# MoE phase: new expert order, three-way token gather, early weight slots in space later used for weight splits, and token norms computed on the logits bank

A Trainium2 kernel in Tile, reviewed for correctness before it was run.

## The reference

~~~python
import jax, jax.numpy as jnp
from jax import lax
import numpy as np
D_MODEL = 1024
BATCH = 1
SEQ = 256
DEPTH = 2
GRID_W = 64
CTX_LEN = 256
D_RNN = D_MODEL
RNN_HEADS = 16
RNN_HEAD_DIM = D_RNN // RNN_HEADS
RNN_CONV_W = 4
RNN_PAD_L = 2
RNN_PAD_R = 1
LRU_C = 8.0
D_CONV = D_MODEL
CONV_W = 31
CONV_PAD = CONV_W // 2
D_FF = 2816
N_EXPERTS = 8
TOP_K = 2
N_BRANCH = 2
N_DENSE = (DEPTH + 1) // 2
N_MOE = DEPTH // 2
EPS = 1e-6
IN_COLS = 2 * D_RNN + 2 * D_CONV + N_BRANCH * D_MODEL
SPLITS = (D_RNN, 2 * D_RNN, 2 * D_RNN + D_CONV, 2 * D_RNN + 2 * D_CONV)
kernel_name = 'hybrid_rglru_conformer_moe_dit'
def _rmsnorm(x, g):
    xf = x.astype(jnp.float32)
    y = xf * lax.rsqrt(jnp.mean(xf * xf, axis=-1, keepdims=True) + EPS)
    return (y * g.astype(jnp.float32)).astype(x.dtype)
def _layernorm(x, g, b):
    xf = x.astype(jnp.float32)
    mu = jnp.mean(xf, axis=-1, keepdims=True)
    var = jnp.mean(jnp.square(xf - mu), axis=-1, keepdims=True)
    y = (xf - mu) * lax.rsqrt(var + EPS) * g.astype(jnp.float32) + b.astype(jnp.float32)
    return y.astype(x.dtype)
def _modulate(h, shift, scale):
    return h * (1 + scale) + shift
def _dwconv_seq(u, w, b, pad_l, pad_r):
    y = lax.conv_general_dilated(u, w[:, None, :].astype(u.dtype), window_strides=(1,),
                                 padding=((pad_l, pad_r),), dimension_numbers=('NWC', 'WIO', 'NWC'),
                                 feature_group_count=u.shape[-1])
    return y + b
def _dwconv_rows(u, w, b):
    bsz, L, C = u.shape
    rows = L // GRID_W
    u4 = u.reshape(bsz, rows, GRID_W, C)
    y = lax.conv_general_dilated(u4, w[:, None, None, :].astype(u.dtype), window_strides=(1, 1),
                                 padding=((CONV_PAD, CONV_PAD), (0, 0)),
                                 dimension_numbers=('NHWC', 'HWIO', 'NHWC'), feature_group_count=C)
    return y.reshape(bsz, L, C) + b
def _lin_scan(a, b, reverse, h0=None):
    def combine(first, second):
        a1, b1 = first
        a2, b2 = second
        return a1 * a2, a2 * b1 + b2
    a_cum, h = lax.associative_scan(combine, (a, b), reverse=reverse, axis=1)
    if h0 is None:
        return h
    return h + a_cum * h0[:, None, :]
def _rglru_dir(uc, wr, br, wi, bi, lam, reverse, h0=None):
    bsz, L, _ = uc.shape
    uh = uc.reshape(bsz, L, RNN_HEADS, RNN_HEAD_DIM)
    r = jax.nn.sigmoid(jnp.einsum('blhi,hij->blhj', uh, wr).reshape(bsz, L, D_RNN) + br)
    gi = jax.nn.sigmoid(jnp.einsum('blhi,hij->blhj', uh, wi).reshape(bsz, L, D_RNN) + bi)
    log_a = -LRU_C * r.astype(jnp.float32) * jax.nn.softplus(-lam.astype(jnp.float32))
    a = jnp.exp(log_a)
    b = jnp.sqrt(-jnp.expm1(2.0 * log_a)) * (gi * uc).astype(jnp.float32)
    return _lin_scan(a, b, reverse, h0)
def _rglru_bidir(u, conv_w, conv_b, wr, br, wi, bi, lam, h0_f=None, h0_b=None):
    uc = _dwconv_seq(u, conv_w, conv_b, RNN_PAD_L, RNN_PAD_R)
    hf = _rglru_dir(uc, wr[0], br[0], wi[0], bi[0], lam[0], False, h0_f)
    hb = _rglru_dir(uc, wr[1], br[1], wi[1], bi[1], lam[1], True, h0_b)
    return hf, hb
def _mixer(h, w_in, rnn_conv_w, rnn_conv_b, wr, br, wi, bi, lam, conv_w, conv_b, ln_g, ln_b,
           w_a, w_b, w_out, on_grid, h0_f=None, h0_b=None):
    z = h @ w_in
    u_rnn, g_rnn, u_glu, g_glu, g_mrg = jnp.split(z, SPLITS, axis=-1)
    hf, hb = _rglru_bidir(u_rnn, rnn_conv_w, rnn_conv_b, wr, br, wi, bi, lam, h0_f, h0_b)
    y_a = ((hf + hb).astype(h.dtype) * jax.nn.gelu(g_rnn)) @ w_a
    v = u_glu * jax.nn.sigmoid(g_glu)
    v = _dwconv_rows(v, conv_w, conv_b) if on_grid else _dwconv_seq(v, conv_w, conv_b, CONV_PAD, CONV_PAD)
    y_b = jax.nn.silu(_layernorm(v, ln_g, ln_b)) @ w_b
    g_a, g_b = jnp.split(jax.nn.sigmoid(g_mrg), N_BRANCH, axis=-1)
    out = (g_a * y_a + g_b * y_b) @ w_out
    return out, hf[:, -1], hb[:, 0]
def _swiglu(h, w1, w3, w2):
    return (jax.nn.silu(h @ w1) * (h @ w3)) @ w2
def _moe(h, router, w1, w3, w2):
    logits = (h @ router).astype(jnp.float32)
    top_v, top_i = lax.top_k(logits, TOP_K)
    weights = jax.nn.softmax(top_v, axis=-1)
    combine = jnp.sum(jax.nn.one_hot(top_i, N_EXPERTS, dtype=jnp.float32) * weights[..., None], axis=-2)
    combine = combine.astype(h.dtype)
    out = jnp.zeros_like(h)
    for e in range(N_EXPERTS):
        out = out + combine[..., e:e + 1] * _swiglu(h, w1[e], w3[e], w2[e])
    return out
def _ffn(h, i, ffn_w1, ffn_w3, ffn_w2, moe_router, moe_w1, moe_w3, moe_w2):
    j = i // 2
    if i % 2 == 0:
        return _swiglu(h, ffn_w1[j], ffn_w3[j], ffn_w2[j])
    return _moe(h, moe_router[j], moe_w1[j], moe_w3[j], moe_w2[j])
def setup_inputs(seed: int = 0) -> dict:
    key = jax.random.key(seed)
    ks = iter(jax.random.split(key, 48))
    D = D_MODEL
    def nrm(shape, scale):
        return scale * jax.random.normal(next(ks), shape, jnp.float32)
    a_init = jax.random.uniform(next(ks), (DEPTH, 2, D_RNN), jnp.float32, 0.9, 0.999)
    return {
        'x': nrm((BATCH, SEQ, D), 1.0),
        'c': nrm((BATCH, D), 1.0),
        'ctx': nrm((BATCH, CTX_LEN, D), 1.0),
        'c_ctx': nrm((D,), 1.0),
        'mod_w': nrm((DEPTH, D, 6 * D), 0.5 * D ** -0.5),
        'mod_b': nrm((DEPTH, 6 * D), 0.02),
        'norm1_g': 1.0 + nrm((DEPTH, D), 0.1),
        'norm2_g': 1.0 + nrm((DEPTH, D), 0.1),
        'w_in': nrm((DEPTH, D, IN_COLS), D ** -0.5),
        'rnn_conv_w': nrm((DEPTH, RNN_CONV_W, D_RNN), RNN_CONV_W ** -0.5),
        'rnn_conv_b': nrm((DEPTH, D_RNN), 0.02),
        'lru_wr': nrm((DEPTH, 2, RNN_HEADS, RNN_HEAD_DIM, RNN_HEAD_DIM), RNN_HEAD_DIM ** -0.5),
        'lru_br': nrm((DEPTH, 2, D_RNN), 0.02),
        'lru_wi': nrm((DEPTH, 2, RNN_HEADS, RNN_HEAD_DIM, RNN_HEAD_DIM), RNN_HEAD_DIM ** -0.5),
        'lru_bi': nrm((DEPTH, 2, D_RNN), 0.02),
        'lru_lam': jnp.log(a_init) - jnp.log1p(-a_init),
        'conv_w': nrm((DEPTH, CONV_W, D_CONV), CONV_W ** -0.5),
        'conv_b': nrm((DEPTH, D_CONV), 0.02),
        'conv_ln_g': 1.0 + nrm((DEPTH, D_CONV), 0.1),
        'conv_ln_b': nrm((DEPTH, D_CONV), 0.02),
        'w_branch_a': nrm((DEPTH, D_RNN, D), D_RNN ** -0.5),
        'w_branch_b': nrm((DEPTH, D_CONV, D), D_CONV ** -0.5),
        'w_out': nrm((DEPTH, D, D), D ** -0.5),
        'ffn_w1': nrm((N_DENSE, D, D_FF), D ** -0.5),
        'ffn_w3': nrm((N_DENSE, D, D_FF), D ** -0.5),
        'ffn_w2': nrm((N_DENSE, D_FF, D), D_FF ** -0.5),
        'moe_router': nrm((N_MOE, D, N_EXPERTS), D ** -0.5),
        'moe_w1': nrm((N_MOE, N_EXPERTS, D, D_FF), D ** -0.5),
        'moe_w3': nrm((N_MOE, N_EXPERTS, D, D_FF), D ** -0.5),
        'moe_w2': nrm((N_MOE, N_EXPERTS, D_FF, D), D_FF ** -0.5),
        'final_g': 1.0 + nrm((D,), 0.1),
    }
def reference(x, c, ctx, c_ctx, mod_w, mod_b, norm1_g, norm2_g, w_in, rnn_conv_w, rnn_conv_b,
              lru_wr, lru_br, lru_wi, lru_bi, lru_lam, conv_w, conv_b, conv_ln_g, conv_ln_b,
              w_branch_a, w_branch_b, w_out, ffn_w1, ffn_w3, ffn_w2, moe_router, moe_w1, moe_w3,
              moe_w2, final_g):
    sc = jax.nn.silu(c)
    scc = jax.nn.silu(c_ctx)
    for i in range(DEPTH):
        last = i == DEPTH - 1
        mod_x = jnp.split((sc @ mod_w[i] + mod_b[i])[:, None, :], 6, axis=-1)
        mod_c = jnp.split((scc @ mod_w[i] + mod_b[i])[None, None, :], 6, axis=-1)
        lru = (lru_wr[i], lru_br[i], lru_wi[i], lru_bi[i], lru_lam[i])
        mix_p = (w_in[i], rnn_conv_w[i], rnn_conv_b[i], *lru, conv_w[i], conv_b[i], conv_ln_g[i],
                 conv_ln_b[i], w_branch_a[i], w_branch_b[i], w_out[i])
        hc = _modulate(_rmsnorm(ctx, norm1_g[i]), mod_c[0], mod_c[1])
        if last:
            hf_c, hb_c = _rglru_bidir(hc @ w_in[i][:, :D_RNN], rnn_conv_w[i], rnn_conv_b[i], *lru)
            s_f, s_b = hf_c[:, -1], hb_c[:, 0]
        else:
            out_c, s_f, s_b = _mixer(hc, *mix_p, False)
            ctx = ctx + mod_c[2] * out_c
            hc2 = _modulate(_rmsnorm(ctx, norm2_g[i]), mod_c[3], mod_c[4])
            ctx = ctx + mod_c[5] * _ffn(hc2, i, ffn_w1, ffn_w3, ffn_w2, moe_router, moe_w1, moe_w3, moe_w2)
        hx = _modulate(_rmsnorm(x, norm1_g[i]), mod_x[0], mod_x[1])
        out_x, _, _ = _mixer(hx, *mix_p, True, s_f, s_b)
        x = x + mod_x[2] * out_x
        hx2 = _modulate(_rmsnorm(x, norm2_g[i]), mod_x[3], mod_x[4])
        x = x + mod_x[5] * _ffn(hx2, i, ffn_w1, ffn_w3, ffn_w2, moe_router, moe_w1, moe_w3, moe_w2)
    return _rmsnorm(x, final_g)
_drawn_inputs = setup_inputs
def setup_inputs(seed=0):
    import zlib
    import numpy as np
    out = dict(_drawn_inputs(seed))
    spreads = {}
    factors = {'rnn_conv_b': 2.771,
     'lru_br': 54.753,
     'lru_bi': 31.991,
     'conv_b': 2.939,
     'conv_ln_g': 3.029,
     'conv_ln_b': 8.0,
     'ctx': 2.94}
    for name, (base, spread) in spreads.items():
        noise = np.random.default_rng([zlib.crc32(name.encode()), seed]).standard_normal(out[name].shape)
        drawn = base * np.exp(spread * noise) if base else spread * noise
        out[name] = __import__('jax').numpy.asarray(drawn.astype(out[name].dtype))
    for name, factor in factors.items():
        out[name] = (out[name] * factor).astype(out[name].dtype)
    return out
~~~

## The kernel before

This version passed the check below.

Parts that the change does not touch are left out, as marked.

~~~python
from contextlib import ExitStack, contextmanager
import concourse.bass as bass
import concourse.tile as tile
from concourse import mybir
F32 = mybir.dt.float32
F32R = mybir.dt.float32r
I32 = mybir.dt.int32
AF = mybir.ActivationFunctionType
ALU = mybir.AluOpType
AX = mybir.AxisListType
P = 128
D = 1024
KD = D // P
T = 512
TC = 256
FF = 2816
NF = FF // P
NE = 8
DEPTH = 2
EPS = 1e-6
CONVW = 31
GRID = 64
PIECE = 1024
CH = 4 * PIECE
CAP = 128
MCH = 2 * PIECE
NMC = NF // 2
NMS = NE * NMC
NJ = 3 * NMC
HALF = P // 2
SEQ = (0, 1, 4, 2, 5, 3, 6, 7)
BIG = (1, 2, 3)
CAPS = tuple(CAP if p in BIG else HALF for p in range(NE))
SEQ2 = (0, NE, 1, 2, 3, 4, 5, 6, 7)
BIG2 = (0, NE, 1, 2, 3)
HIGH = 200
WHEN0 = {4: (0, 1, -1), 5: (2,), 6: (3, -1), 7: (4,), 8: (5, -1), 9: (6,), 10: (7, -1)}
WHEN1 = {4: (-1,), 5: (2,), 6: (3,), 8: (-1,), 9: (4,), 10: (5,), 12: (-1,), 13: (6,), 14: (7,), 15: (-1,)}
LAG1 = (0, 0)
SCW = 38
RINGA, RINGB, XB = 9, 5, 1
def _moe_order(seq):
    order, n = [], len(seq) * NMC
    for m in range(n + 1):
        if m < n:
            order += [(seq[m // NMC], m % NMC * 3 + q) for q in range(2)]
        if m:
            order.append((seq[(m - 1) // NMC], (m - 1) % NMC * 3 + 2))
    return order
MOE_ORDER = _moe_order(SEQ) + _moe_order(SEQ2)
def _vec_layout():
# ... lines 52 to 56 left out
    for name, w in (("n1", 8), ("mb", 48)):
        for i in range(DEPTH):
            add((name, i), w)
    for name, w in (("sel", 8), ("eps", 2), ("id", P), ("om", P), ("o1", P), ("s32", P)):
        add(name, w)
    first = n
# ... lines 63 to 104 left out
NG = NF // 2
PLAN = _stream_plan()
class Trunk:
    def __init__(self, ctx, tc, wd, wm, wv, sr, xt, vec, out, dbg=None, stop=None):
        self.tc, self.nc = tc, tc.nc
        self.wv, self.sr = wv, sr
# ... lines 111 to 128 left out
    def order(self, ins, before):
        self.tc.add_manual_dep(ins, before, mybir.DependencyInfo(
            mybir.DependencyClass.NoSync, mybir.DependencyReason.DATA), reason="order")
    def chunk(self, what, pool=None, parts=1):
        assert PLAN[self.ci] == what, (PLAN[self.ci], what)
        t = (pool or self.raw).tile([P, CH], F32, tag="raw", name="raw")
# ... lines 135 to 170 left out
    def mod_rows(self):
# ... lines 172 to 184 left out
        for b in range(nb):
# ... lines 186 to 189 left out
            acc = self.small.tile([P, 2, 2], F32, tag="acc", name="acc")
# ... lines 191 to 198 left out
    def split(self, src):
        hi = self.hl.tile([P, PIECE], F32R, tag="wh", name="wh")
        lo = self.hl.tile([P, PIECE], F32R, tag="wl", name="wl")
# ... lines 202 to 209 left out
    def later(self, delta):
# ... lines 211 to 213 left out
        self.tc.cur_priority = p
    def act_f(self, out, in_, func, **kw):
        ins = self.nc.scalar.activation(out, in_, func, **kw).ins
        if self.last_act is not None:
            self.order(ins, self.last_act)
        self.last_act = ins.name
    def preload(self, func):
        t = self.small.tile([P, 2], F32, tag="pre", name="pre")
        self.act_f(t, self.v("eps", 0, 2), func)
    def ps(self, name="ps"):
        return self.psum.tile([P, 512], F32, tag="ps", name=name)
    def warm(self, n, cols=TC):
        ps = self.ps("pwarm")
        for _ in range(n):
# ... lines 228 to 230 left out
    def mm(self, w, a, c0, c1, out=None):
# ... lines 232 to 239 left out
        return o
    def colsum(self, get, n, tag):
        nc = self.nc
        ps = self.ps("pcol")
# ... lines 244 to 250 left out
    def square(self, tiles, c0, c1, tag):
        def get(k):
            sq = self.t2(tag, "sq")
            if isinstance(tiles[k], tuple):
# ... lines 255 to 271 left out
    def rstd_cols(self, ev, n, rs=None):
# ... lines 273 to 278 left out
        rs = self.small.tile([P, 4], F32, tag="rs", name="rs") if rs is None else rs
# ... lines 280 to 282 left out
        return rs
    def spread(self, rs, n, tag):
        nc = self.nc
        dg = self.t2(tag, "dg")
# ... lines 287 to 295 left out
    def norm_steps(self, i, X, c0, c1, gs, sec, outs, lag=0):
# ... lines 297 to 303 left out
        self.modulate(i, X, c0, c1, gs, sec, outs, r, range(KD))
    def modulate(self, i, X, c0, c1, gs, sec, outs, r, ks):
        nc = self.nc
        for k in ks:
# ... lines 308 to 325 left out
    def mod_chunk(self, i, q, pool=None, got=None):
# ... lines 327 to 341 left out
        ev = self.small.tile([P, 512], F32, tag="ev", name="ev", bufs=1)
# ... lines 343 to 362 left out
    def gains(self, i, key, sec, k0=0, n=KD, gs=None):
        if gs is None:
            gs = self.small.tile([P, KD, 2], F32, tag="gs", name="gs", bufs=4)
# ... lines 366 to 369 left out
    def begin(self, X, hx, m0):
        nc = self.nc
        gs = self.small.tile([P, KD, 2], F32, tag="gs", name="gs", bufs=4)
# ... lines 373 to 391 left out
        def take(j, part=None):
            src = raw[:, j * PIECE:(j + 1) * PIECE]
            if part == 0:
                t = [self.hl.tile([P, PIECE], F32R, tag=nm, name=nm) for nm in ("wh", "wl")]
                w.append([[x[:, h * 512:(h + 1) * 512] for h in range(2)] for x in t])
                self.one = t, nc.scalar.activation(t[0], src, AF.Copy).ins.name
            elif part == 1:
                hi, lo = self.one[0]
                ins = nc.vector.tensor_tensor(lo, src, hi.bitcast(F32), op=ALU.subtract).ins
                self.order(ins, self.made[1])
                self.first = self.one[1], ins.name
            elif j < 3:
                w.append([[t[:, h * 512:(h + 1) * 512] for h in range(2)] for t in self.split(src)])
            else:
# ... lines 406 to 410 left out
        g = [steps(q) for q in range(4)]
        self.warm(7, 512)
        ev = self.colsum(self.square2(X), T, "g")
        self.warm(1)
        rs = self.rstd_cols(ev, T)
        m = self.mod_chunk(0, 0, got=m0)
        next(m)
        r = self.spread(rs, T, "g")
        next(m, None)
        self.warm(2)
        self.last_pe, self.wz = None, self.vec[:, VO["id"]:VO["id"] + 512]
        raw = self.chunk(tuple(what), parts=2)
        take(0, 0)
        next(g[0], None)
        for j in range(1, 4):
            take(j)
# ... lines 427 to 440 left out
    def lru_consts(self):
        nc, sm = self.nc, self.small
        cneg = sm.tile([P, DEPTH, 16], F32, tag="cneg", name="cneg", bufs=1)
        cpos = sm.tile([P, DEPTH, 16], F32, tag="cpos", name="cpos", bufs=1)
        cneg2 = sm.tile([P, DEPTH, 16], F32, tag="cneg2", name="cneg2", bufs=1)
        y = sm.tile([P, DEPTH, 16], F32, tag="ly", name="ly", bufs=1)
        a = sm.tile([P, DEPTH, 16], F32, tag="la", name="la", bufs=1)
        e = sm.tile([P, DEPTH, 16], F32, tag="le", name="le", bufs=1)
        d = sm.tile([P, DEPTH, 16], F32, tag="ld", name="ld", bufs=1)
        s2 = sm.tile([P, DEPTH, 16], F32, tag="ls2", name="ls2", bufs=1)
# ... lines 451 to 468 left out
        self.hb = sm.tile([P, DEPTH, 32], F32, tag="hb", name="hb", bufs=1)
# ... lines 470 to 486 left out
    def swap(self, uc):
        us = self.lrup.tile([P, T], F32, tag="us", name="us", bufs=2)
# ... lines 489 to 491 left out
    def gates(self, i, j, uc, us):
        nc = self.nc
        lw = self.lrup.tile([P, 2, P], F32, tag="lw", name="lw")
# ... lines 495 to 591 left out
    def mixer(self, i, X, hx, u=()):
# ... lines 593 to 598 left out
        def lru(j):
# ... lines 600 to 602 left out
            if j % 2:
                todo.append(self.lru_batch(i, rg[-2:]))
        def at(n):
            for q in when.get(n, ()):
                if q < 0:
# ... lines 608 to 693 left out
    def mix_out(self, i, X, m, streams, after=None):
        src = [self.hold(("wo", i, j)) for j in range(8)]
        hg = self.small.tile([P, KD, 2], F32, tag="hg", name="hg")
# ... lines 697 to 788 left out
    def run(self, ctx):
        tc, nc = self.tc, self.nc
        self.cst = ctx.enter_context(tc.tile_pool(name="cst", bufs=1))
        self.vec = self.cst.tile([P, NV], F32, tag="vec", name="vec")
        xs = self.cst.tile([P, KD, TC], F32, tag="xs", name="xs")
        self.small = ctx.enter_context(tc.tile_pool(name="small", bufs=2))
        self.mod = [self.cst.tile([P, 48, 2], F32, tag=f"mod{i}", name=f"mod{i}") for i in range(DEPTH)]
        self.sc = self.cst.tile([P, KD, SCW], F32, tag="sc", name="sc")
# ... lines 797 to 802 left out
        W = dict(reuse_waits="tile")
        tags = {"ya": 16, "g": 16, "cv": 8, "hx": 16, "lt": 2}
        left, right, base = ExitStack(), ExitStack(), ExitStack()
        xc = left.enter_context(tc.tile_pool(name="xc", bufs=1)).tile([P, KD, TC], F32, tag="xc", name="xc")
        X = [(xc[:, k, :], xs[:, k, :]) for k in range(KD)]
        self.psum = base.enter_context(tc.tile_pool(name="psum", bufs=8, space=bass.MemoryType.PSUM))
        self.hl = left.enter_context(tc.tile_pool(name="hl", bufs=4))
        self.raw = left.enter_context(tc.tile_pool(name="raw", bufs=2))
        actr = right.enter_context(tc.tile_pool(name="actr", bufs=1, side="right"))
        self.lrup = right.enter_context(tc.tile_pool(name="lrup", bufs=2, side="right"))
        self.t2 = lambda tag, name, dt=F32: (actl if tag == "ya" else actr).tile(
            [P, 512], dt, tag=tag, name=name, bufs=tags[tag])
        start = tc.tile_pool(name="start", bufs=2)
# ... lines 816 to 825 left out
        actl = left.enter_context(tc.tile_pool(name="actl", bufs=1, **W))
# ... lines 827 to 845 left out
        m = self.mixer(1, X, hx1)
        self.preload(AF.Sqrt)
        right.close()
        self.mrawa = ctx.enter_context(tc.tile_pool(name="mrawa", bufs=RINGA, side="right", **W))
        self.rp = ctx.enter_context(tc.tile_pool(name="rp", bufs=1, side="right", **W))
# ... lines 851 to 854 left out
        def route(s, j):
            if j < 3:
                for _ in range(RINGA // 3):
                    self.mfetch()
            if j:
                self.route_tile(X, j - 1)
        self.mix_out(1, X, m, (1,), route)
        self.route_tile(X, KD - 1)
        assert self.ci == len(PLAN) and not self.bgs
        left.close()
        if self.stop == "m1":
            base.close()
            return
        self.mtok = ctx.enter_context(tc.tile_pool(name="mtok", bufs=1, **W))
        self.mrawb = ctx.enter_context(tc.tile_pool(name="mrawb", bufs=RINGB, **W))
        self.hl = ctx.enter_context(tc.tile_pool(name="mhl", bufs=3, **W))
        self.mp = ctx.enter_context(tc.tile_pool(name="mp", bufs=1, **W))
        self.moe(X)
        base.close()
    def lru_begin(self, i):
        assert PLAN[i] == ("lru", i, 0)
        self.lwd = self.wd[i][:, 0:KD * 2 * P].rearrange("p (j g m) -> p j g m", j=KD, g=2)
    def mfetch(self):
        n = self.mi
        pool = self.mrawa if n % (RINGA + RINGB) < RINGA else self.mrawb
        t = pool.tile([P, MCH], F32, tag="mraw", name="mraw")
        e, j = MOE_ORDER[n]
        if e % NE == 0:
            src = self.wm[j]
        else:
            if e not in self.eids:
                self.eids[e] = self.nc.values_load(
                    self.eid[0:1, e:e + 1], engines=[mybir.EngineType.SP], min_val=0, max_val=NE - 1,
# ... lines 888 to 892 left out
    def mnext(self):
        if not self.mq:
            self.mfetch()
        return self.mq.pop(0)
    def route_begin(self):
        nc = self.nc
        rp = self.rp
        self.t2 = lambda tag, name, dt=F32: rp.tile([P, TC], dt, tag="rt", name=name, bufs=3)
        self.gx = self.gains(1, "n2", 4)
        shift = self.mod[1][:, 24:32, 0]
        rt = self.v("rt", 0, KD * NE).rearrange("p (k e) -> p k e", k=KD)
        rsh = rp.tile([P, KD + 1, NE], F32, tag="rsh", name="rsh")
        nc.vector.tensor_tensor(rsh[:, 0:KD], rt, shift.unsqueeze(2).to_broadcast([P, KD, NE]), op=ALU.mult)
        nc.vector.tensor_reduce(rsh[:, KD], rsh[:, 0:KD].rearrange("p k e -> p e k"), axis=AX.X, op=ALU.add)
        yield 1
        pr = self.ps("pshr")
        one = self.v("o1", 0, P)
        nc.tensor.matmul(pr[:, 0:NE], one, rsh[:, KD], start=True, stop=True)
        self.shr = rp.tile([P, NE], F32, tag="shr", name="shr")
        nc.vector.tensor_copy(self.shr, pr[:, 0:NE])
        self.srow = rp.tile([P, D], F32, tag="srow", name="srow")
        yield 1
        for hf in range(2):
            psr = self.ps("psr")
            for q in range(4):
                k = hf * 4 + q
                dg = self.t2("rt", "sdg")[:, 0:P]
                nc.vector.tensor_scalar(dg, self.v("id", 0, P), shift[:, k:k + 1], None, op0=ALU.mult)
                nc.tensor.matmul(psr[:, q * P:(q + 1) * P], one, dg, start=True, stop=True)
                if q % 2:
                    yield 1
            nc.vector.tensor_copy(self.srow[:, hf * 512:(hf + 1) * 512], psr)
    def route_tile(self, X, k):
        nc = self.nc
        if self.ptok is None:
            self.ptok = [[self.ps("ptok") for hf in range(2)] for tt in range(2)]
            self.pssq = self.ps("pssq")
            self.plog = self.ps("plog")
        rt = self.v("rt", 0, KD * NE).rearrange("p (k e) -> p k e", k=KD)
        xg, xs = X[k]
        nc.scalar.activation(xg, xs, AF.Copy, scale=self.gx[:, k, 0:1])
        sq = self.t2("rt", "sq")
        nc.scalar.activation(sq, xs, AF.Square)
        g = k % 4
        for tt in range(2):
            xt = xg[:, tt * P:(tt + 1) * P]
            nc.tensor.transpose(self.ptok[tt][k // 4][:, g * P:(g + 1) * P], xt, self.v("id", 0, P))
            nc.tensor.matmul(self.plog[:, (tt * KD + k) * NE:(tt * KD + k + 1) * NE], xt, rt[:, k, :], start=True,
                             stop=True)
        nc.tensor.matmul(self.pssq[32 * g:32 * g + 32, 0:TC], self.v("om", 0, 32), sq, start=(k < 4), stop=(k >= 4),
                         tile_position=(0, 32 * g))
    def route_end(self):
        nc, mp = self.nc, self.mp
        ev = self.t2("rt", "cev")
        nc.scalar.copy(ev, self.pssq[:, 0:TC])
        rs = self.rstd_cols(ev, TC)
        self.warm(6)
        rt_t = lambda nm, shape: mp.tile(shape, F32, tag=nm, name=nm)
        self.L = L = rt_t("L", [P, 2, NE])
        nc.vector.tensor_reduce(L, self.plog[:, 0:2 * KD * NE].rearrange("p (t k e) -> p t e k", t=2, k=KD),
                                axis=AX.X, op=ALU.add)
        for tt in range(2):
            nc.vector.scalar_tensor_tensor(L[:, tt, :], L[:, tt, :], rs[:, tt:tt + 1], self.shr, op0=ALU.mult,
                                           op1=ALU.add)
        G, E = rt_t("G", [P, 2, NE, NE]), rt_t("E", [P, 2, NE, NE])
# ... lines 958 to 964 left out
        nc.vector.tensor_tensor(G, G, E, op=ALU.add)
        rank = rt_t("rank", [P, 2, NE])
        self.sel = sel = rt_t("sel", [P, 2, NE])
        nc.vector.tensor_reduce(rank, G, axis=AX.X, op=ALU.add)
        chosen = nc.vector.tensor_scalar(sel, rank, 1.5, None, op0=ALU.is_lt).ins.name
        pp = self.ps("ppos")
        self.pv = pv = pp[:, 0:3 * NE].rearrange("p (t e) -> p t e", t=3)
        tri, one = self.v("tri", 0, P), self.v("o1", 0, P)
        nc.tensor.matmul(pv[:, 0, :], tri, sel[:, 0, :], start=True, stop=True)
# ... lines 974 to 976 left out
        self.tok = [tuple(self.mtok.tile([P, D], F32R, tag=nm, name=nm, bufs=2) for nm in ("tkh", "tkl"))
                    for tt in range(2)]
        t = [mp.tile([P, D], F32, tag=nm, name="tk") for nm in ("yh", "yl")]
# ... lines 980 to 996 left out
    def gather_lead(self, t):
        nc = self.nc
        xes = self.mp.tile([P, KD, HALF], F32, tag="xes", name="xes", bufs=2)
        for h in range(4):
            ps = self.ps("pgat")
            for q in range(2):
                k = 2 * h + q
                for tt in range(2):
                    ins = nc.tensor.matmul(ps[:, q * HALF:(q + 1) * HALF], t[tt][:, k * P:(k + 1) * P],
                                           self.oh[0][tt][:, 0:HALF], start=(tt == 0), stop=(tt == 1)).ins
            nc.scalar.activation(xes[:, 2 * h:2 * h + 2, :], ps[:, 0:P].rearrange("p (k m) -> p k m", k=2), AF.Copy)
        return xes
    def token_split(self, t, last):
        nc = self.nc
        for tt, (hi, lo) in enumerate(self.tok):
            for hf in range(2):
                cs = slice(hf * 512, (hf + 1) * 512)
                nc.scalar.activation(hi[:, cs], t[tt][:, cs], AF.Copy)
                ins = nc.vector.tensor_tensor(lo[:, cs], t[tt][:, cs], hi[:, cs].bitcast(F32), op=ALU.subtract).ins
                self.order(ins, last)
    def route_sort(self):
        nc, mp = self.nc, self.mp
        pv, sel = self.pv, self.sel
        rt_t = lambda nm, shape: mp.tile(shape, F32, tag=nm, name=nm)
        one = self.v("o1", 0, P)
        nc.tensor.matmul(pv[:, 2, :], one, sel[:, 0, :], start=True, stop=False)
        nc.tensor.matmul(pv[:, 2, :], one, sel[:, 1, :], start=False, stop=True)
        cnt, led, rank = (rt_t(nm, [P, NE]) for nm in ("cnt", "led", "crank"))
        nc.vector.tensor_copy(cnt, pv[:, 2, :])
        nc.vector.tensor_tensor(led, cnt, self.v("lead", 0, NE), op=ALU.add)
        G, E = rt_t("G2", [P, NE, NE]), rt_t("E2", [P, NE, NE])
        sq = [P, NE, NE]
        other, own = led.unsqueeze(1).to_broadcast(sq), led.unsqueeze(2).to_broadcast(sq)
        nc.vector.tensor_tensor(G, other, own, op=ALU.is_gt)
        nc.vector.tensor_tensor(E, other, own, op=ALU.is_equal)
        nc.vector.tensor_tensor(E, E, self.v("lt", 0, NE * NE).rearrange("p (a b) -> p a b", a=NE), op=ALU.mult)
        nc.vector.tensor_tensor(G, G, E, op=ALU.add)
        nc.vector.tensor_reduce(rank, G, axis=AX.X, op=ALU.add)
        io = self.v("iota", 0, NE)
        self.perm = perm = rt_t("perm", sq)
        nc.vector.tensor_tensor(perm, rank.unsqueeze(1).to_broadcast(sq), io.unsqueeze(2).to_broadcast(sq),
                                op=ALU.is_equal)
        self.poss = self.sorted(self.pos, "poss")
        nc.vector.tensor_tensor(E, perm, io.unsqueeze(1).to_broadcast(sq), op=ALU.mult)
        nc.vector.tensor_reduce(led, E, axis=AX.X, op=ALU.add)
        self.eid = mp.tile([P, NE], I32, tag="eid", name="eid")
        nc.vector.tensor_copy(self.eid, led)
        nc.vector.tensor_tensor(G, perm, cnt.unsqueeze(1).to_broadcast(sq), op=ALU.mult)
        nc.vector.tensor_reduce(cnt, G, axis=AX.X, op=ALU.add)
        nc.vector.tensor_tensor(cnt, cnt, self.v("caps", 0, NE), op=ALU.subtract)
        over = rt_t("over", [P, 1])
        nc.vector.tensor_reduce(over, cnt, axis=AX.X, op=ALU.max)
        nc.vector.tensor_scalar(over, over, 0.0, None, op0=ALU.max)
        self.cint = mp.tile([P, 1], I32, tag="cint", name="cint")
        nc.vector.tensor_copy(self.cint, over)
    def sorted(self, src, nm):
        nc, mp = self.nc, self.mp
        four = [P, 2, NE, NE]
        t = mp.tile(four, F32, tag="E", name="srt")
        nc.vector.tensor_tensor(t, src.unsqueeze(2).to_broadcast(four), self.perm.unsqueeze(1).to_broadcast(four),
                                op=ALU.mult)
        out = mp.tile([P, 2, NE], F32, tag=nm, name=nm)
        nc.vector.tensor_reduce(out, t, axis=AX.X, op=ALU.add)
        return out
    def route_weights(self):
        nc, mp = self.nc, self.mp
        L, sel = self.L, self.sel
        rt_t = lambda nm, shape: mp.tile(shape, F32, tag=nm, name=nm)
        mx, w, sm = rt_t("mx", [P, 2]), rt_t("w", [P, 2, NE]), rt_t("sm", [P, 2])
        comb = rt_t("comb", [P, 2, NE])
        self.order(nc.vector.tensor_reduce(mx, L, axis=AX.X, op=ALU.max).ins, self.last_oh)
        nc.vector.tensor_tensor(w, L, mx.unsqueeze(2).to_broadcast([P, 2, NE]), op=ALU.subtract)
        self.act_f(w, w, AF.Exp)
        nc.vector.tensor_tensor(w, w, sel, op=ALU.mult)
        nc.vector.tensor_reduce(sm, w, axis=AX.X, op=ALU.add)
        nc.vector.reciprocal(sm, sm)
        nc.vector.tensor_tensor(comb, w, sm.unsqueeze(2).to_broadcast([P, 2, NE]), op=ALU.mult)
        self.comb = self.sorted(comb, "combs")
    def moe(self, X):
        tc, nc = self.tc, self.nc
        xe, self.eids, self.bigs = {}, {}, BIG
        t, last = self.route_end()
        xe[0] = self.gather_lead(t)
        self.route_sort()
        self.route_weights()
        self.token_split(t, last)
        def run(*what):
            self.experts(X, xe, *what)
            self.finish()
        self.over = None
        self.ysl = self.mp.tile([P, 512], F32, tag="ysl", name="ysl")
        run(SEQ)
        with tc.If(self.over > 0):
            more = self.mp.tile([P, 2, NE + 1], F32, tag="more", name="more")
            nc.vector.tensor_tensor(more[:, :, 0:NE], self.poss,
                                    self.v("caps", 0, NE).unsqueeze(1).to_broadcast([P, 2, NE]), op=ALU.subtract)
            nc.vector.tensor_scalar(more[:, :, NE], more[:, :, 0], -float(CAP), None, op0=ALU.add)
            self.poss, self.bigs = more, BIG2
            self.give_back(X)
            run(SEQ2, True)
    def dump_small(self, name, t):
        if name in self.dbg:
            self.nc.sync.dma_start(self.dbg[name], t)
    def onehot(self, es, pos=None):
        pos = self.poss if pos is None else pos
        oh = []
        for tt in range(2):
            p = self.mp.tile([P, 2, P], F32R, tag="oh", name="oh", bufs=2)
            for q, e in enumerate(es):
                ins = self.nc.vector.tensor_scalar(p[:, q], self.v("iota" if e in self.bigs else "iota2", 0, P),
                                                   pos[:, tt, e:e + 1], None, op0=ALU.is_equal).ins
            oh.append(p.rearrange("p a b -> p (a b)"))
        self.last_oh = ins.name
        for q, e in enumerate(es):
            self.oh[e] = [p[:, q * P:(q + 1) * P].bitcast(F32) for p in oh]
        return oh
    def gather(self, es, xe, oh):
        nc, mp = self.nc, self.mp
        n = P * len(es)
        for e in es:
            if e in self.bigs:
                xe[e] = [(self.mtok if s else mp).tile([P, KD, P], F32R, tag=f"xe{s}", name=f"xe{s}", bufs=XB)
                         for s in range(2)]
            else:
                xe[e] = mp.tile([P, KD, HALF], F32, tag="xes", name="xes", bufs=2)
        for h in range(4):
            ks = slice(2 * h, 2 * h + 2)
            for s in range(2):
                ps = self.ps("pgat")
                for k in (2 * h, 2 * h + 1):
                    for tt in range(2):
                        nc.tensor.matmul(ps[:, (k % 2) * n:(k % 2 + 1) * n], self.tok[tt][s][:, k * P:(k + 1) * P],
                                         oh[tt][:, 0:n], start=(tt == 0), stop=(tt == 1))
                pv = ps[:, 0:2 * n].rearrange("p (k q m) -> p q k m", k=2, m=P)
                for q, e in enumerate(es):
                    if e in self.bigs:
                        ins = nc.scalar.activation(xe[e][s][:, ks, :], pv[:, q], AF.Copy).ins
                    elif s == 0:
                        ins = nc.scalar.activation(xe[e][:, ks, :], pv[:, q, :, 0:HALF], AF.Copy).ins
                    else:
                        nc.vector.tensor_tensor(xe[e][:, ks, :], xe[e][:, ks, :], pv[:, q, :, 0:HALF], op=ALU.add)
            yield 1
        if es[0] == 0:
            self.last_act = ins.name
    def slots(self, e):
        nc, mp = self.nc, self.mp
        pt = self.ps("ppw")
        p = self.oh[e]
        for tt in range(2):
            nc.tensor.transpose(pt[:, tt * P:(tt + 1) * P], p[tt], self.v("id", 0, P))
        for tt in range(2):
            nc.tensor.matmul(pt[:, TC:TC + NE], p[tt], self.comb[:, tt, :], start=(tt == 0), stop=(tt == 1))
        oht = mp.tile([P, TC], F32R if e in self.bigs else F32, tag="oht", name="oht", bufs=3)
        nc.vector.tensor_copy(oht, pt[:, 0:TC])
        ws = mp.tile([P, 2], F32, tag="ws", name="ws", bufs=3)
        nc.vector.tensor_copy(ws[:, 0:1], pt[:, TC + e % NE:TC + e % NE + 1])
        return oht, ws[:, 0:1]
    def up_big(self, raw, xe):
        nc, mp = self.nc, self.mp
        p1 = self.ps("s1")
# ... lines 1157 to 1164 left out
        return self.swish(p1, 256)
    def up_small(self, raw, xe):
        nc = self.nc
        p1 = self.ps("s2")
# ... lines 1169 to 1176 left out
    def swish(self, p1, n):
        hd = self.mp.tile([P, 256], F32, tag="hd", name="hd", bufs=2)[:, 0:n]
# ... lines 1179 to 1182 left out
    def turn_big(self, hd):
# ... lines 1184 to 1187 left out
        hh = mp.tile([P, 256], F32R, tag="hh", name="hh", bufs=2)
        hl = mp.tile([P, 256], F32R, tag="hlo", name="hlo", bufs=2)
# ... lines 1190 to 1192 left out
    def turn_small(self, hd):
# ... lines 1194 to 1201 left out
        hs = self.mp.tile([P, P], F32, tag="hs", name="hs", bufs=2)
# ... lines 1203 to 1230 left out
    def combine_big(self, X, py, oht, ws):
        nc = self.nc
        yh, yl = (self.mp.tile([P, D], F32R, tag=nm, name=nm) for nm in ("yh", "yl"))
# ... lines 1234 to 1249 left out
    def combine_small(self, X, py, oht, ws):
        nc = self.nc
        ys = self.mp.tile([P, 512], F32, tag="yh", name="ys")
# ... lines 1253 to 1266 left out
    def row(self, col, hf):
        nc = self.nc
        ps = self.ps("prow")
        for q in range(4):
            dg = self.t2("rt", "rdg")[:, 0:P]
            nc.vector.tensor_scalar(dg, self.v("id", 0, P), col(4 * hf + q), None, op0=ALU.mult)
            nc.tensor.matmul(ps[:, q * P:(q + 1) * P], self.v("o1", 0, P), dg, start=True, stop=True)
        return ps
    def prepare(self, X, c):
        nc = self.nc
        if c == 0:
            self.grow, self.frow = (self.hl.tile([P, D], F32, tag="wl", name=nm) for nm in ("grow", "frow"))
            self.z = [self.hl.tile([P, D], F32, tag="wh", name="z") for _ in range(2)]
        elif c in (1, 2):
            r = slice((c - 1) * HALF, c * HALF)
            ps = self.row(lambda k: self.mod[1][:, 40 + k, 0:1], c - 1)
            nc.scalar.copy(self.grow[r, 0:512], ps[r, :])
        elif c in (3, 4):
            ps = self.row(lambda k: self.v("fg", k), c - 3)
            nc.scalar.copy(self.frow[:, (c - 3) * 512:(c - 2) * 512], ps)
        elif 5 <= c < 9:
            tt, hf = (c - 5) // 2, (c - 5) % 2
            ps = self.ps("pz")
            for q in range(4):
                nc.tensor.transpose(ps[:, q * P:(q + 1) * P], X[4 * hf + q][1][:, tt * P:(tt + 1) * P],
                                    self.v("id", 0, P))
            nc.scalar.copy(self.z[tt][:, hf * 512:(hf + 1) * 512], ps)
    def finish(self):
        nc, mp = self.nc, self.mp
        py, (oht, ws) = self.lastly
        ys = self.ysl
        nc.vector.scalar_tensor_tensor(ys, py, ws, self.grow[:, 0:512], op0=ALU.mult, op1=ALU.mult)
        self.given = ys, oht
        junk = self.hl.tile([P, D], F32, tag="wl", name="junk")
        ss = mp.tile([P, 2, 2], F32, tag="ss", name="ss")
        rs = mp.tile([P, 2], F32, tag="rsf", name="rsf")
        half = [slice(q * 512, (q + 1) * 512) for q in range(2)]
        for tt in range(2):
            po = [self.ps("pfin") for _ in range(2)]
            for q in range(2):
                r = slice(q * HALF, (q + 1) * HALF)
                nc.tensor.matmul(po[q], oht[r, tt * P:(tt + 1) * P], ys[r, :], start=True, stop=True,
                                 tile_position=(q * HALF, 0))
            for q in range(2):
                z = self.z[tt][:, half[q]]
                nc.vector.tensor_tensor(z, z, po[q], op=ALU.add)
                nc.scalar.activation(junk[:, half[q]], z, AF.Square, accum_out=ss[:, tt, q:q + 1])
        nc.vector.tensor_tensor(rs, ss[:, :, 0], ss[:, :, 1], op=ALU.add)
        self.act_f(rs, rs, AF.Sqrt, bias=self.v("eps"), scale=1.0 / D)
        nc.vector.reciprocal(rs, rs)
        o = mp.tile([P, D], F32, tag="yl", name="o")
        for q in range(2):
# ... lines 1319 to 1327 left out
    def give_back(self, X):
        nc = self.nc
        ys, oht = self.given
        for d in range(4):
            po = [self.ps("pcmb") for _ in range(2)]
            for q in range(2):
                r = slice(q * HALF, (q + 1) * HALF)
                nc.tensor.matmul(po[q][:, 0:TC], ys[r, d * P:(d + 1) * P], oht[r, :], start=True, stop=True,
                                 tile_position=(q * HALF, 0))
            for q in range(2):
                xs = X[4 * q + d][1]
                nc.vector.tensor_tensor(xs, xs, po[q][:, 0:TC], op=ALU.add)
    def experts(self, X, xe, seq, alone=False):
        pw, py = {}, {}
        self.last_down = None
        steps = [(s, c) for s in range(len(seq)) for c in range(NMC)]
        prev = tail = None
        for n in range(len(steps) + 2):
            if n < len(steps):
                s, c = steps[n]
                e = seq[s]
                big = e in self.bigs
                if alone and c == 0:
                    oh = self.onehot((e,))
                    pw[e] = self.slots(e)
                    for _ in self.gather((e,), xe, oh):
                        pass
                if c == 0:
                    py[e] = [self.ps("y") for _ in range(2 if big else 1)]
                self.ahead = 60 if n else 0
                raw = [self.mnext() for _ in range(2)]
                new = (e, c, (self.up_big if big else self.up_small)(raw, xe[e]))
                if n == len(steps) - 1:
                    self.preload(AF.Sqrt)
                if e == seq[-1]:
                    self.prepare(X, c)
                if n == 2 and not alone:
                    pw[e] = self.slots(e)
                at = (c - 4 if s == 0 else c - 1 if not big else -1)
                es = [] if alone else [seq[q] for q in (s + 1, s + 2) if q < NE][:1 if s + 1 < NE and seq[s + 1] not in self.bigs else 2]
                if at == 0 and es:
                    oh = self.onehot(es)
                elif at == 2 and es:
                    for _ in self.gather(es, xe, oh):
                        pass
                elif at == 4 and es:
                    for q in es:
                        pw[q] = self.slots(q)
                if n == 2 * NMC - 1 and self.over is None:
                    self.over = self.nc.values_load(self.cint[0:1, 0:1], min_val=0, max_val=2 * TC)
            else:
                new = None
            if prev:
                pe, pc, ph = prev
                big = pe in self.bigs
                if n == 1:
                    ph = (self.turn_big if big else self.turn_small)(ph)
                (self.down_big if big else self.down_small)(py[pe], self.mnext(), ph, pc)
                if pc == NMC - 1 and pe == seq[-1]:
                    self.lastly = py.pop(pe)[0], pw.pop(pe)
                elif pc == NMC - 1:
                    tail = (self.combine_big if big else self.combine_small)(X, py.pop(pe), *pw.pop(pe))
            if tail:
                if next(tail, 0) == 0:
                    tail = None
            prev = new if n == 0 else (*new[:2], (self.turn_big if new[0] in self.bigs else self.turn_small)(new[2])) if new else None
        while tail:
            if next(tail, 0) == 0:
                tail = None
def layout(inputs):
# ... lines 1398 to 1431 left out
    put("iota", np.tile(np.arange(P, dtype=f32), (P, 1)))
    put("iota2", np.tile(np.arange(P, dtype=f32) % HALF, (P, 1)))
    put("caps", np.tile(np.array(CAPS, f32), (P, 1)))
    put("lead", np.tile((np.arange(NE) == 0).astype(f32) * 4096.0, (P, 1)))
    put("lt", np.tile((np.arange(NE)[None, :] < np.arange(NE)[:, None]).astype(f32).reshape(1, -1), (P, 1)))
# ... lines 1437 to 1444 left out
    for n, what in enumerate(PLAN):
# ... lines 1446 to 1453 left out
        elif what[0] == "lru":
            i = what[1]
            b = wd[n][:, 0:KD * 2 * P].reshape(P, KD, 2, P).copy()
            for dr in range(2):
                for g, nm in enumerate(("lru_wr", "lru_wi")):
                    w = a[nm][i, dr].reshape(KD, 2, HALF, HALF)
                    b[g * HALF:(g + 1) * HALF, :, dr].reshape(HALF, KD, 2, HALF)[...] = w.transpose(2, 0, 1, 3)
            wd[n][:, 0:KD * 2 * P] = b.reshape(P, -1)
        else:
            for q, (nm, i, j) in enumerate(what):
                d = wd[n][:, q * PIECE:(q + 1) * PIECE]
                if nm == "w2":
# ... lines 1466 to 1468 left out
    wm = np.empty((NE, NMC, 3, P, MCH), f32)
    for g, nm in enumerate(("moe_w1", "moe_w3")):
        w = a[nm][0].reshape(NE, 2, KD // 2, P, NMC, 256).transpose(0, 4, 1, 3, 2, 5)
        wm[:, :, 0:2].reshape(NE, NMC, 2, P, KD // 2, 2, 256)[:, :, :, :, :, g] = w
# ... lines 1473 to 1475 left out
    sr = np.tile(np.concatenate([a["c"][0], a["c_ctx"]])[None], (P, 1)).astype(f32)
    return {"wd": wd, "wm": wm, "wv": wv, "sr": sr, "xt": np.ascontiguousarray(xt), "vec": vec}
def kernel(**inputs):
    import numpy as _np
    import concourse.bacc as _bacc
    import concourse.tile as _tile
    from concourse.bass_utils import run_bass_kernel_spmd as _run
    nc = _bacc.Bacc("TRN2", target_bir_lowering=False, num_devices=1, dynamic_dma_scratch_size=1024)
    arrays, args = {}, []
    for name, a in layout(inputs).items():
        arrays[f"in_{name}_dram"] = a
        args.append(nc.dram_tensor(f"in_{name}_dram", a.shape, F32, kind="ExternalInput").ap())
    args.append(nc.dram_tensor("out_0_dram", (2, P, D), F32, kind="ExternalOutput").ap())
    with _tile.TileContext(nc) as tc, ExitStack() as ctx:
        Trunk(ctx, tc, *args)
    r = _run(nc, [arrays], core_ids=[0])
    got = _np.asarray(r.results[0]["out_0_dram"])
    return _np.ascontiguousarray(got.reshape(TC, D))[None]
~~~

## The change

The change keeps the weight stream of the MoE phase further ahead. Two small experts now run before the first big one, so the space of the hi/lo split pool is free at the start and holds three extra weight chunks, while the second ring grows by one slot. One gather serves experts 4, 1 and 5 with a 256-column moving operand, and later gathers follow the table `ASK`. The router's sum of squares becomes two-column matmuls into the logits bank, which frees a PSUM bank and a pass through SBUF. Several small tiles share tags, and the DMA scratch shrinks, to pay for the ring slot.

~~~diff
--- before.py
+++ after.py
@@ -27,9 +27,10 @@
 NMC = NF // 2
 NMS = NE * NMC
 NJ = 3 * NMC
 HALF = P // 2
-SEQ = (0, 1, 4, 2, 5, 3, 6, 7)
+SEQ = (0, 4, 1, 5, 2, 6, 3, 7)
+ASK = {0: (4, 1, 5), 3: (2, 6), 5: (3, 7)}
 BIG = (1, 2, 3)
 CAPS = tuple(CAP if p in BIG else HALF for p in range(NE))
 SEQ2 = (0, NE, 1, 2, 3, 4, 5, 6, 7)
 BIG2 = (0, NE, 1, 2, 3)
@@ -37,9 +38,9 @@
 WHEN0 = {4: (0, 1, -1), 5: (2,), 6: (3, -1), 7: (4,), 8: (5, -1), 9: (6,), 10: (7, -1)}
 WHEN1 = {4: (-1,), 5: (2,), 6: (3,), 8: (-1,), 9: (4,), 10: (5,), 12: (-1,), 13: (6,), 14: (7,), 15: (-1,)}
 LAG1 = (0, 0)
 SCW = 38
-RINGA, RINGB, XB = 9, 5, 1
+RINGA, RINGB, EARLY, XB = 9, 6, 3, 1
 def _moe_order(seq):
     order, n = [], len(seq) * NMC
     for m in range(n + 1):
         if m < n:
@@ -416,9 +417,9 @@
         m = self.mod_chunk(0, 0, got=m0)
         next(m)
         r = self.spread(rs, T, "g")
         next(m, None)
-        self.warm(2)
+        self.warm(5)
         self.last_pe, self.wz = None, self.vec[:, VO["id"]:VO["id"] + 512]
         raw = self.chunk(tuple(what), parts=2)
         take(0, 0)
         next(g[0], None)
@@ -866,18 +867,25 @@
             base.close()
             return
         self.mtok = ctx.enter_context(tc.tile_pool(name="mtok", bufs=1, **W))
         self.mrawb = ctx.enter_context(tc.tile_pool(name="mrawb", bufs=RINGB, **W))
-        self.hl = ctx.enter_context(tc.tile_pool(name="mhl", bufs=3, **W))
         self.mp = ctx.enter_context(tc.tile_pool(name="mp", bufs=1, **W))
+        early = tc.tile_pool(name="early", bufs=EARLY, **W)
+        self.early = early, early.__enter__()
+        self.hl = None
+        self.open_hl = lambda: ctx.enter_context(tc.tile_pool(name="mhl", bufs=3, **W))
         self.moe(X)
         base.close()
     def lru_begin(self, i):
         assert PLAN[i] == ("lru", i, 0)
         self.lwd = self.wd[i][:, 0:KD * 2 * P].rearrange("p (j g m) -> p j g m", j=KD, g=2)
     def mfetch(self):
         n = self.mi
-        pool = self.mrawa if n % (RINGA + RINGB) < RINGA else self.mrawb
+        ring = RINGA + RINGB
+        if ring <= n < ring + EARLY:
+            pool = self.early[1]
+        else:
+            pool = self.mrawa if (n if n < ring else n - EARLY) % ring < RINGA else self.mrawb
         t = pool.tile([P, MCH], F32, tag="mraw", name="mraw")
         e, j = MOE_ORDER[n]
         if e % NE == 0:
             src = self.wm[j]
@@ -925,9 +933,8 @@
     def route_tile(self, X, k):
         nc = self.nc
         if self.ptok is None:
             self.ptok = [[self.ps("ptok") for hf in range(2)] for tt in range(2)]
-            self.pssq = self.ps("pssq")
             self.plog = self.ps("plog")
         rt = self.v("rt", 0, KD * NE).rearrange("p (k e) -> p k e", k=KD)
         xg, xs = X[k]
         nc.scalar.activation(xg, xs, AF.Copy, scale=self.gx[:, k, 0:1])
@@ -938,15 +945,20 @@
             xt = xg[:, tt * P:(tt + 1) * P]
             nc.tensor.transpose(self.ptok[tt][k // 4][:, g * P:(g + 1) * P], xt, self.v("id", 0, P))
             nc.tensor.matmul(self.plog[:, (tt * KD + k) * NE:(tt * KD + k + 1) * NE], xt, rt[:, k, :], start=True,
                              stop=True)
-        nc.tensor.matmul(self.pssq[32 * g:32 * g + 32, 0:TC], self.v("om", 0, 32), sq, start=(k < 4), stop=(k >= 4),
-                         tile_position=(0, 32 * g))
+        for tt in range(2):
+            c = 2 * KD * NE + 2 * (tt * KD + k)
+            self.last_pe = nc.tensor.matmul(self.plog[:, c:c + 2], sq[:, tt * P:(tt + 1) * P], self.v("om", 0, 2),
+                                            start=True, stop=True).ins.name
     def route_end(self):
         nc, mp = self.nc, self.mp
-        ev = self.t2("rt", "cev")
-        nc.scalar.copy(ev, self.pssq[:, 0:TC])
-        rs = self.rstd_cols(ev, TC)
+        rs = mp.tile([P, 2], F32, tag="rsr", name="rsr")
+        c = 2 * KD * NE
+        nc.vector.tensor_reduce(rs, self.plog[:, c:c + 4 * KD].rearrange("p (t k s) -> p t k s", t=2, k=KD)[:, :, :, 0],
+                                axis=AX.X, op=ALU.add)
+        self.act_f(rs, rs, AF.Sqrt, bias=self.v("eps"))
+        nc.vector.reciprocal(rs, rs)
         self.warm(6)
         rt_t = lambda nm, shape: mp.tile(shape, F32, tag=nm, name=nm)
         self.L = L = rt_t("L", [P, 2, NE])
         nc.vector.tensor_reduce(L, self.plog[:, 0:2 * KD * NE].rearrange("p (t k e) -> p t e k", t=2, k=KD),
@@ -1023,9 +1035,9 @@
         nc.tensor.matmul(pv[:, 2, :], one, sel[:, 1, :], start=False, stop=True)
         cnt, led, rank = (rt_t(nm, [P, NE]) for nm in ("cnt", "led", "crank"))
         nc.vector.tensor_copy(cnt, pv[:, 2, :])
         nc.vector.tensor_tensor(led, cnt, self.v("lead", 0, NE), op=ALU.add)
-        G, E = rt_t("G2", [P, NE, NE]), rt_t("E2", [P, NE, NE])
+        G, E = rt_t("G", [P, NE, NE]), rt_t("E", [P, NE, NE])
         sq = [P, NE, NE]
         other, own = led.unsqueeze(1).to_broadcast(sq), led.unsqueeze(2).to_broadcast(sq)
         nc.vector.tensor_tensor(G, other, own, op=ALU.is_gt)
         nc.vector.tensor_tensor(E, other, own, op=ALU.is_equal)
@@ -1083,9 +1095,8 @@
         def run(*what):
             self.experts(X, xe, *what)
             self.finish()
         self.over = None
-        self.ysl = self.mp.tile([P, 512], F32, tag="ysl", name="ysl")
         run(SEQ)
         with tc.If(self.over > 0):
             more = self.mp.tile([P, 2, NE + 1], F32, tag="more", name="more")
             nc.vector.tensor_tensor(more[:, :, 0:NE], self.poss,
@@ -1100,42 +1111,48 @@
     def onehot(self, es, pos=None):
         pos = self.poss if pos is None else pos
         oh = []
         for tt in range(2):
-            p = self.mp.tile([P, 2, P], F32R, tag="oh", name="oh", bufs=2)
+            p = self.mp.tile([P, 5 * HALF], F32R, tag="oh", name="oh", bufs=2)
             for q, e in enumerate(es):
-                ins = self.nc.vector.tensor_scalar(p[:, q], self.v("iota" if e in self.bigs else "iota2", 0, P),
+                w = P if q < 2 else HALF
+                ins = self.nc.vector.tensor_scalar(p[:, q * P:q * P + w],
+                                                   self.v("iota" if e in self.bigs else "iota2", 0, w),
                                                    pos[:, tt, e:e + 1], None, op0=ALU.is_equal).ins
-            oh.append(p.rearrange("p a b -> p (a b)"))
+            oh.append(p)
         self.last_oh = ins.name
-        for q, e in enumerate(es):
+        for q, e in enumerate(es[:2]):
             self.oh[e] = [p[:, q * P:(q + 1) * P].bitcast(F32) for p in oh]
         return oh
     def gather(self, es, xe, oh):
         nc, mp = self.nc, self.mp
-        n = P * len(es)
+        c0 = HALF if len(es) == 3 else 0
+        n = min(P * len(es), 2 * P)
+        at = {e: max(P * q - c0, 0) for q, e in enumerate(es)}
         for e in es:
             if e in self.bigs:
                 xe[e] = [(self.mtok if s else mp).tile([P, KD, P], F32R, tag=f"xe{s}", name=f"xe{s}", bufs=XB)
                          for s in range(2)]
             else:
-                xe[e] = mp.tile([P, KD, HALF], F32, tag="xes", name="xes", bufs=2)
+                xe[e] = (self.rp.tile([P, KD, HALF], F32, tag="srow", name="xes") if e in es[2:] else
+                         mp.tile([P, KD, HALF], F32, tag="xes", name="xes", bufs=2))
         for h in range(4):
             ks = slice(2 * h, 2 * h + 2)
             for s in range(2):
                 ps = self.ps("pgat")
                 for k in (2 * h, 2 * h + 1):
                     for tt in range(2):
                         nc.tensor.matmul(ps[:, (k % 2) * n:(k % 2 + 1) * n], self.tok[tt][s][:, k * P:(k + 1) * P],
-                                         oh[tt][:, 0:n], start=(tt == 0), stop=(tt == 1))
-                pv = ps[:, 0:2 * n].rearrange("p (k q m) -> p q k m", k=2, m=P)
-                for q, e in enumerate(es):
+                                         oh[tt][:, c0:c0 + n], start=(tt == 0), stop=(tt == 1))
+                pv = ps[:, 0:2 * n].rearrange("p (k m) -> p k m", k=2)
+                for e in es:
+                    g = pv[:, :, at[e]:at[e] + (P if e in self.bigs else HALF)]
                     if e in self.bigs:
-                        ins = nc.scalar.activation(xe[e][s][:, ks, :], pv[:, q], AF.Copy).ins
+                        ins = nc.scalar.activation(xe[e][s][:, ks, :], g, AF.Copy).ins
                     elif s == 0:
-                        ins = nc.scalar.activation(xe[e][:, ks, :], pv[:, q, :, 0:HALF], AF.Copy).ins
+                        ins = nc.scalar.activation(xe[e][:, ks, :], g, AF.Copy).ins
                     else:
-                        nc.vector.tensor_tensor(xe[e][:, ks, :], xe[e][:, ks, :], pv[:, q, :, 0:HALF], op=ALU.add)
+                        nc.vector.tensor_tensor(xe[e][:, ks, :], xe[e][:, ks, :], g, op=ALU.add)
             yield 1
         if es[0] == 0:
             self.last_act = ins.name
     def slots(self, e):
@@ -1293,9 +1310,9 @@
             nc.scalar.copy(self.z[tt][:, hf * 512:(hf + 1) * 512], ps)
     def finish(self):
         nc, mp = self.nc, self.mp
         py, (oht, ws) = self.lastly
-        ys = self.ysl
+        ys = self.rp.tile([P, 512], F32, tag="srow", name="ysl")
         nc.vector.scalar_tensor_tensor(ys, py, ws, self.grow[:, 0:512], op0=ALU.mult, op1=ALU.mult)
         self.given = ys, oht
         junk = self.hl.tile([P, D], F32, tag="wl", name="junk")
         ss = mp.tile([P, 2, 2], F32, tag="ss", name="ss")
@@ -1346,8 +1363,11 @@
             if n < len(steps):
                 s, c = steps[n]
                 e = seq[s]
                 big = e in self.bigs
+                if big and self.hl is None:
+                    self.early[0].__exit__(None, None, None)
+                    self.hl = self.open_hl()
                 if alone and c == 0:
                     oh = self.onehot((e,))
                     pw[e] = self.slots(e)
                     for _ in self.gather((e,), xe, oh):
@@ -1362,18 +1382,21 @@
                 if e == seq[-1]:
                     self.prepare(X, c)
                 if n == 2 and not alone:
                     pw[e] = self.slots(e)
-                at = (c - 4 if s == 0 else c - 1 if not big else -1)
-                es = [] if alone else [seq[q] for q in (s + 1, s + 2) if q < NE][:1 if s + 1 < NE and seq[s + 1] not in self.bigs else 2]
+                es = () if alone else ASK.get(s, ())
+                at = c - 4 if s == 0 else c - 1
                 if at == 0 and es:
                     oh = self.onehot(es)
                 elif at == 2 and es:
                     for _ in self.gather(es, xe, oh):
                         pass
                 elif at == 4 and es:
-                    for q in es:
+                    for q in es[:2]:
                         pw[q] = self.slots(q)
+                elif s == 1 and at == 3 and not alone:
+                    self.onehot(ASK[0][2:])
+                    pw[ASK[0][2]] = self.slots(ASK[0][2])
                 if n == 2 * NMC - 1 and self.over is None:
                     self.over = self.nc.values_load(self.cint[0:1, 0:1], min_val=0, max_val=2 * TC)
             else:
                 new = None
@@ -1479,9 +1502,9 @@
     import numpy as _np
     import concourse.bacc as _bacc
     import concourse.tile as _tile
     from concourse.bass_utils import run_bass_kernel_spmd as _run
-    nc = _bacc.Bacc("TRN2", target_bir_lowering=False, num_devices=1, dynamic_dma_scratch_size=1024)
+    nc = _bacc.Bacc("TRN2", target_bir_lowering=False, num_devices=1, dynamic_dma_scratch_size=256)
     arrays, args = {}, []
     for name, a in layout(inputs).items():
         arrays[f"in_{name}_dram"] = a
         args.append(nc.dram_tensor(f"in_{name}_dram", a.shape, F32, kind="ExternalInput").ap())
~~~

## The check

The check is the build for the chip, then a run in the instruction-level simulator with its race detector on. The run must end, and the outputs must be finite and agree with the reference within bounds. The ways it can end:

A. it passes
B. a data race: two accesses to the same memory (SBUF, PSUM or DRAM) that nothing orders, a PSUM bank conflict among them
C. a semaphore race: a wait that different increments can meet, or an increment or clear that is not ordered with a wait and can change what the wait sees
D. deadlock or hang: instructions wait on each other for ever, whether the build finds the cycle, the simulator stops, or the run times out
E. NaN or inf turns up in an output or on the way
F. wrong values: finite, but they differ from the reference by more than the check allows
G. a read of memory that was never written or still holds another tile's data, or an access out of bounds
H. the build refuses the kernel: no space, an operand or instruction that the hardware rules do not allow, or a check of the builder such as low-precision accumulation
I. the chip stops the program with an error

## The review, before the run

**Weight ring.** Step 0 takes 2 chunks and each later step of the sequence takes 3. Chunks 15 to 17 go to `early` and are read at steps 5 and 6. For n ≥ 18 the index is `(n - EARLY) % 15`, so chunk 18 lands in `mrawa` behind chunk 0 and the 9/6 rotation continues, into the second sequence too. `early` closes at the first big expert: `SEQ[2] = 1`, step 22. All its readers are traced by then. `mhl` opens on the same space with `reuse_waits="tile"`, so the split tiles wait on the early chunks' readers. Both pools are 24 KiB (3×8 and 2×3×4).

**`self.hl = None` until step 22.** The visible users are `split`, `prepare` and `finish`. Small experts appear to use the raw fp32 weights; their bodies are partly hidden.

**Three-way gather.** `oh` is 320 columns: expert 4 in 0:128 (two copies), 1 in 128:256, 5 in 256:320. `c0 = 64` and n = 256 read 64:320, all written. The offsets are 0, 64 and 192, with widths 64, 128 and 64. Two k blocks fill the 512 columns of a bank exactly. With two experts the offsets are 0 and 128; with one, n = 128. Safe.

**One-hots and slots.** Expert 5 has only 64 columns in the first call, so step 15 rebuilds a full one before `slots(5)`. The `elif` is reached because `at` is 3 there, which no earlier branch tests. Every expert has its `pw` entry before its pop. `oht` has 3 slots. At step 15, experts 0, 4, 1 and 5 want one, but expert 0's combine began at step 11 and does not depend on `slots(5)`.

**Tag `E`, bufs=1.** In `route_sort`, `E` lives across `self.sorted(self.pos, "poss")`, whose temporary now has the same tag. It must wait for `E, perm, io...` and `tensor_reduce(led, E...)`, which come later in the code. Neither reads `poss`, and no manual edge points back, so they can be scheduled first. There is no cycle. The `G` of `route_end` is dead after its `rank`.

**Tag `srow`.** It holds the shift row, then expert 5's `xes`, then `ysl`. Each ends before the next is needed. In the `If`, `give_back` reads the old `ysl` before the second `finish` writes a new one.

**Other token tiles.** `xes` has two slots: 0 then 6, and 4 then 7. `xe0`/`xe1` are refilled only after the previous big expert's last up step.

**Norm on `plog`.** Logits take columns 0:128 and the sums 128:160. Every matmul is a one-shot group. As the Trainium skill's page "PSUM — Partial Sum Buffer" says, `first_mm` clears bits and not data, so earlier columns survive. The `(t k s)` view matches `2 * (tt * KD + k)`. The value is right if `om` holds 1/D, which the old use suggests.

**Least trusted: the tail before the last expert.** Expert 3, a big one, now precedes expert 7. `prepare` reads `X[0..3]` at c = 5 and `X[4..7]` at c = 6, before that step's `next(tail)`. `combine_big` must therefore finish k 0–3 in five calls and k 4–7 in six. The hidden body is 16 lines. One call for `yh`/`yl` and four for pairs of k fits; one call per k would lose the last updates of the first token half. The pair form matches the four-step shape of `give_back` and `gather`.

**Space.** The visible tiles give: rings and split space 144 KiB, `mtok` 20, `mp` about 31, `rp` about 7.3, constants and `small` about 21. That is about 223 of 224 KiB, less 256 B of scratch. It is tight, and hidden tags could tip it. The sharing of `ysl`, `G2` and `E2` and the smaller scratch look sized to fit. The smaller scratch matters only if a DMA uses the GpSimd queue; none is visible.

Chances: A 65%, B 3%, C 1%, D 6%, E 1%, F 10%, G 3%, H 10%, I 1%.
Forecast: A

## The result

The version deadlocked.

~~~text
DeadlockException: Deadlock detected!
Tile ysl_22419 (needed by I-22420, InstTensorScalarPtr from kernel.py::1315) is waiting for a slot of tag 'srow' of pool 'rp' (bufs=1); all of that tag's slots are held by ysl_15682.
If the tiles on a line above must be live at the same time, raise bufs= for their tag or give some of them another tag.
  line 1512, in kernel: with _tile.TileContext(nc) as tc, ExitStack() as ctx:
~~~

## Why

The fault is in where `ysl` is created. Before the change one line above the first sequence made one tile, `self.ysl = self.mp.tile([P, 512], F32, tag="ysl", name="ysl")`, and each `finish` used it with `ys = self.ysl`. After the change every call makes a new tile in a one-slot tag:

`ys = self.rp.tile([P, 512], F32, tag="srow", name="ysl")`

`moe` calls `finish` twice through `run`. In code order:

1. `run(SEQ)` ends in the first `finish`. It writes the first `ysl`, reads it in its own matmuls and stores it with `self.given = ys, oht`.
2. `with tc.If(self.over > 0):` opens. Inside, `self.give_back(X)` reads the first `ysl` in its matmuls.
3. Still inside, `run(SEQ2, True)` ends in the second `finish`, which writes a second `ysl`.

Only `finish` uses that name, so the two tiles in the message are these two. The holder `ysl_15682` comes first in the code and belongs to the call before the `If`. The waiter `ysl_22419` belongs to the call inside it. Counting down the hunk that starts at 1310, line 1315 is the `scalar_tensor_tensor(ys, py, ws, ...)` that first writes the new tile.

By plain program order the last read of the holder, in `give_back`, precedes the waiter's first write, so one slot would seem enough. The message says that the slot never comes free for the waiter. The likely reason is the `If`. Its body is scheduled as one discrete unit, and the holder was written outside it and has readers inside. Its release would have to hold whether or not the branch is taken, so it would fall after the block. The waiter sits inside that block and cannot proceed without the slot, so the block cannot end.

The neighbouring tiles fit this reading. `oht` is also written before the `If` and read by `give_back`, but its tag has `bufs=3`, so one held slot leaves two. The old `ysl` needed no second slot, because both calls wrote one tile and ordinary dependencies ordered the reads before the rewrite. The other `srow` tiles, the shift row and expert 5's `xes`, are not named in the message. Inside the `If` the gathers pass a single expert, so `es[2:]` is empty and they ask for no `srow` slot.

No repair is shown. A small one keeps the space saving: in `moe`, before `run(SEQ)`, write `self.ysl = self.rp.tile([P, 512], F32, tag="srow", name="ysl")`, and in `finish` restore `ys = self.ysl` (not run). A tile takes its slot at its first write, so it still follows the shift row and `xes`, and the second `finish` needs no new slot. That removes the request the message names, since it restores the single-tile scheme of the version that passed. Raising `srow` to two slots would cost another 4 KiB per partition, the size of the shift row; whether that fits is not known.

The new `SEQ`, `ASK`, the early ring, the norms on `plog` and the shared `G` and `E` tags have no part in this message. Whether they are correct is not settled, because the build stopped here. The message also does not print when the holder's release was due. The role of the `If` is inferred from the code order, from the single line of the report and from the version that passed.

## On a chip

No program reaches a chip, because the exception is raised while the kernel is built, on the `with _tile.TileContext(nc) as tc` line. The memory reuse itself looks harmless: the earlier version kept both values in one tile and passed, so the harm appears to lie in slot bookkeeping across the `If`. This rests on the tool message and the code.

## The review in hindsight

The review looked at the right tag and closed it too soon: "Each ends before the next is needed. In the `If`, `give_back` reads the old `ysl` before the second `finish` writes a new one." That establishes the order of the data accesses. It assumes, without checking, that a slot comes free right after its last reader in code order, even when the tile was written outside an `If` and that reader stands inside it.

The code showed the difference. The removed `self.ysl` line made one tile for both calls, while the new line in `finish` makes two with one slot. The `with tc.If(self.over > 0):` body holds both `self.give_back(X)`, which keeps the first alive, and `run(SEQ2, True)`, which asks for the second. Since the body is scheduled as one unit, the review should have asked whether a tile written before the body and read inside it can be released in its middle.

`oht`, which crosses the same boundary with `bufs=3`, would have been a useful contrast. The review counted its slots only for the first sequence. It gave D 6% and named the tail before the last expert as the least trusted place, and the message does not concern that place.

## What to carry to other kernels

When a tile that was created once becomes a tile created per call, list every call and count slots again, above all for a tag with `bufs=1`. If one call precedes an `If` and another stands inside it, and the first tile is also read inside, allow for the first slot being held through the whole block. Either create the tile once and rewrite it after the last read of its old value in code order, or give the tag a spare slot, and build again. An order of reads and writes that is safe for the data does not by itself show that the slot is free.
